# A change to a kernel

A Trainium2 kernel in raw Bass. Each change is traced through the code before it is run; then its result is given, and at the end why.

## The inputs

From the reference program:

~~~python
D_MODEL = 1024
BATCH = 1
SEQ = 1024
DEPTH = 1
N_META = 16
D_INNER = 2 * D_MODEL
D_ATTN = D_INNER // 4
D_CONV = D_INNER // 4
D_SSM = D_INNER // 2
ATTN_HEADS = 4
ATTN_QK_DIM = D_ATTN // (2 * ATTN_HEADS)
ATTN_V_DIM = 2 * ATTN_QK_DIM
SCONV_WIDTH = 3
SSM_HEAD_DIM = 64
SSM_HEADS = D_SSM // SSM_HEAD_DIM
SSM_GROUPS = 4
SSM_STATE = 128
SSM_CONV_WIDTH = 4
SSM_CONV_DIM = D_SSM + 2 * SSM_GROUPS * SSM_STATE
CHUNK = 128
N_PAD = CHUNK - N_META
NORM_EPS = 1e-5
MASK_VALUE = -1e30
IN_SPLIT_SIZES = (D_ATTN, D_ATTN, D_ATTN, D_ATTN,
                  D_CONV, D_CONV, D_CONV, D_CONV,
                  D_SSM, SSM_CONV_DIM, SSM_HEADS)
N_IN = sum(IN_SPLIT_SIZES)
IN_SPLIT_POINTS = tuple(int(s) for s in np.cumsum(IN_SPLIT_SIZES)[:-1])
kernel_name = "hybrid_diffattn_shortconv_ssd_meta"
_drawn_inputs = setup_inputs
def setup_inputs(seed: int = 0) -> dict:
    key = jax.random.key(seed)
    ks = jax.random.split(key, 16)
    nrm = jax.random.normal
    dt0 = jnp.exp(jax.random.uniform(ks[11], (DEPTH, SSM_HEADS), minval=math.log(1e-3), maxval=math.log(1e-1)))
    return {
        "x": nrm(ks[0], (BATCH, SEQ, D_MODEL), jnp.float32),
        "meta_tokens": nrm(ks[1], (N_META, D_MODEL), jnp.float32),
        "norm_w": 1.0 + 0.02 * nrm(ks[2], (DEPTH, D_MODEL), jnp.float32),
        "w_in": nrm(ks[3], (DEPTH, D_MODEL, N_IN), jnp.float32) * D_MODEL ** -0.5,
        "w_out": nrm(ks[4], (DEPTH, D_INNER, D_MODEL), jnp.float32) * D_INNER ** -0.5,
        "attn_lambda": 0.1 * nrm(ks[5], (DEPTH, 4, ATTN_QK_DIM), jnp.float32),
        "attn_norm_w": 1.0 + 0.02 * nrm(ks[6], (DEPTH, ATTN_V_DIM), jnp.float32),
        "sconv_w": nrm(ks[7], (DEPTH, SCONV_WIDTH, D_CONV), jnp.float32) * SCONV_WIDTH ** -0.5,
        "ssm_conv_w": nrm(ks[8], (DEPTH, SSM_CONV_WIDTH, SSM_CONV_DIM), jnp.float32) * SSM_CONV_WIDTH ** -0.5,
        "ssm_conv_b": 0.02 * nrm(ks[9], (DEPTH, SSM_CONV_DIM), jnp.float32),
        "ssm_a_log": jnp.log(jax.random.uniform(ks[10], (DEPTH, SSM_HEADS), minval=1.0, maxval=16.0)),
        "ssm_dt_bias": dt0 + jnp.log(-jnp.expm1(-dt0)),
        "ssm_d": 1.0 + 0.02 * nrm(ks[12], (DEPTH, SSM_HEADS), jnp.float32),
        "ssm_norm_w": 1.0 + 0.02 * nrm(ks[13], (DEPTH, D_SSM), jnp.float32),
        "final_norm_w": 1.0 + 0.02 * nrm(ks[14], (D_MODEL,), jnp.float32),
    }
def setup_inputs(seed=0):
    import zlib
    import numpy as np
    out = dict(_drawn_inputs(seed))
    spreads = {}
    factors = {'norm_w': 2.699,
     'attn_lambda': 23.9,
     'attn_norm_w': 64.0,
     'ssm_conv_b': 29.152,
     'ssm_d': 64.0,
     'ssm_norm_w': 39.976,
     'final_norm_w': 8.251}
    for name, (base, spread) in spreads.items():
        noise = np.random.default_rng([zlib.crc32(name.encode()), seed]).standard_normal(out[name].shape)
        drawn = base * np.exp(spread * noise) if base else spread * noise
        out[name] = __import__('jax').numpy.asarray(drawn.astype(out[name].dtype))
    for name, factor in factors.items():
        out[name] = (out[name] * factor).astype(out[name].dtype)
    return out
~~~

## The kernel

This version passes the check below. Parts that the changes do not touch are left out, as marked.

~~~python
import math
from contextlib import ExitStack
import numpy as np
import concourse.bass as bass
from concourse import mybir
F32 = mybir.dt.float32
F32R = mybir.dt.float32r
BF16 = mybir.dt.bfloat16
ALU = mybir.AluOpType
ACT = mybir.ActivationFunctionType
AX = mybir.AxisListType
P = 128
D = 1024
T = 1024
META = 16
L = META + T
PIECES = 3
PW = 348
LP = PIECES * PW
KD = D // P
HEADS = 4
QK = 64
QB = T // P
CH = QB + 1
SH = 16
R = SH // HEADS
HD = 64
GW = R * HD
XB = 4
OB = 4
XT = D // P
KO = 2 * D // P
HALF = D // 2
EPS = 1e-5
LAM_INIT = 0.8 - 0.6 * math.exp(-0.3 * 0)
MASK = -1e30
O_TOP = 2.0 ** 64
C_Q, C_K, C_V, C_G, C_CB, C_CC, C_CH, C_GC = (512 * n for n in range(8))
C_Z, C_XS, C_B, C_C, C_DT = 4096, 5120, 6144, 6656, 7168
TILES = [(C_Q, P), (C_K, P), (C_V, P), (C_G, P), (C_XS, GW), (C_XS + P, GW), (C_B, P), (C_C, P),
         (C_Z, GW), (C_Z + P, GW), (C_CB, P), (C_CC, P), (C_CH, P), (C_GC, P)]
NT = len(TILES)
(TQ, TK, TV, TG, TXS0, TXS1, TB, TC, TZ0, TZ1, TCB, TCC, TCH, TGC) = range(NT)
SHARED = (TZ1, TCB)
PZ = TZ0 * PIECES
PPI = (NT - 2) * PIECES + QB
def first_piece(t):
    return min(t, TZ0) * PIECES if t <= TZ1 else PZ + QB + (t - TCB) * PIECES
def tile_of(p):
    return divmod(p, PIECES) if p < PZ else (TCB + (p - PZ - QB) // PIECES, (p - PZ - QB) % PIECES)
R_CW, R_CB, R_SW, R_SN, R_NW, R_AN, R_END = 0, 64, 80, 92, 100, 108, 109
# ... lines 52 to 77 left out
    def pieces(n):
        for _ in range(n):
            at = len(done)
            if at in beside:
                out.append((beside[at], 0, 1))
            out.extend(units[at])
            done.append(at)
    done = []
# ... lines 86 to 109 left out
def schedule(last):
    out = []
    def add(name, arg=0, d=0):
        if not (last and d):
            out.append((name, arg, d))
    def ahead(name, t, d):
        add(name, t % NT, d + t // NT)
    def filler(units, slots):
        state = [0, 0.0]
        def fill(weight=1.0):
            state[1] += weight
            while state[0] < len(units) and state[0] < len(units) * state[1] / slots - 1e-9:
                emit(units[state[0]])
                state[0] += 1
        return fill
    def emit(unit):
        for name, arg, d in unit:
            if name in ("load", "split"):
                ahead(name, arg, d)
            else:
                add(name, arg, d)
# ... lines 131 to 190 left out
    for c in range(1, CH + 3):
        f = [slots[c - 1] * w for w in SCAN_SPLIT]
        if c < CH:
            add("chunk", c)
        if 1 <= c - 2 < CH:
            add("norm", c - 2)
        fill(f[0])
        if c - 1 < CH:
            add("scan", c - 1)
            if 0 < c < CH - 1:
# ... lines 201 to 208 left out
            add("out_y", 0)
            add("out_y", 1)
            add("out_begin")
    add("store_ssm")
    if last:
        for unit in tail:
            emit(unit)
# ... lines 216 to 220 left out
PAUSE = 4
ATT_SPLIT = (.3, .3, .4)
SCAN_SPLIT = (.2, .6, .2)
ATT_FILL = (1.5, 1.5, 2, 2, 2, 2, 2.5, 2.5, 1)
SCAN_FILL = (1,) * 8 + (1.5, 1.5, 0)
LAST_FILL = (1,) * 9 + (0, 0)
BODY = schedule(False)
LAST = schedule(True)
AHEAD = ahead()
DVE_OWN = 82
class Chain:
    def __init__(self, sem, per):
        self.sem, self.per, self.base, self.n, self.before = sem, per, 0, 0, None
    def begin(self, i):
        if self.before is None:
            self.before = self.n
        self.base, self.n = self.before + i * self.per, 0
    def end(self):
        assert self.n == self.per, self.n
    def __call__(self, eng, ins):
        self.n += 1
        ins.then_inc(self.sem, 1)
        eng.wait_ge(self.sem, self.base + self.n)
def tiles_of(tc):
    return -(-(min((tc + 1) * PW, L) - META) // P) + 1
def token_cols(c):
    return (0, META) if c == 0 else (META + P * (c - 1), META + P * c)
def build(nc, x, meta_tokens, norm_w, w_in, w_out, attn_lambda, attn_norm_w, sconv_w, ssm_conv_w,
          ssm_conv_b, ssm_a_log, ssm_dt_bias, ssm_d, ssm_norm_w, final_norm_w, out, y_dram, acum_dram):
# ... lines 250 to 253 left out
    with ExitStack() as ctx:
        def sb(name, shape, dt=F32):
            return ctx.enter_context(nc.sbuf_tensor(name, shape, dt))
        def sem(name):
            return ctx.enter_context(nc.semaphore(name))
        u_hi = sb("u_hi", [P, KD, LP], F32R)
        u_lo = sb("u_lo", [P, KD, LP], F32R)
        w_raw = sb("w_raw", [P, 2, KD, P])
        w_hi = sb("w_hi", [P, 2, KD, P], F32R)
        w_lo = sb("w_lo", [P, 2, KD, P], F32R)
        work = sb("work", [P, 12528])
        taken = [0]
        def part(n):
            taken[0] += n
            return work[:, taken[0] - n:taken[0]]
        q_map = [part(LP), part(LP)]
        k_t = part(LP)
        v_t = part(LP)
        gate = part(LP)
        prob_flat = part(2 * L)
        prob = [prob_flat[:, 0:L], prob_flat[:, L:2 * L]]
        z_n = prob_flat[:, 0:QB * GW].rearrange("p (c n) -> p c n", c=QB)
# ... lines 276 to 279 left out
        b_t, c_t = bc_flat[:, 0:LP], bc_flat[:, LP:2 * LP]
        dt_rows = bc_flat[0:SH, 0:CH * P]
        raw = part(3 + LP)
        y_raw = work[:, 0:OB * T].rearrange("p (b n) -> p b n", b=OB)
        h_res = work[:, OB * T:OB * T + QB * D].rearrange("p (t d) -> p t d", t=QB)
        assert OB * T <= 4 * LP and OB * T + QB * D <= taken[0] <= 12528
        y_hi = u_hi[:, :, :].rearrange("p k n -> p (k n)")[:, 0:OB * T].rearrange("p (b n) -> p b n", b=OB)
        y_lo = u_lo[:, :, :].rearrange("p k n -> p (k n)")[:, 0:OB * T].rearrange("p (b n) -> p b n", b=OB)
        wo_raw = w_raw[:, :, :, :].rearrange("p b k n -> p (b k n)").rearrange("p (b n) -> p b n", b=OB)
        wo_hi = w_hi[:, :, :, :].rearrange("p b k n -> p (b k n)").rearrange("p (b n) -> p b n", b=OB)
        wo_lo = w_lo[:, :, :, :].rearrange("p b k n -> p (b k n)").rearrange("p (b n) -> p b n", b=OB)
        th_tile = sb("th_tile", [P, LP])
        th_piece = sb("th_piece", [P, 2, PW])
        v_blk = sb("v_blk", [P, QB, P])
        a_t = sb("a_t", [P, QB, P])
        conv_b_s = sb("conv_b_s", [P, LP])
        conv_u = sb("conv_u", [P, 2 + LP])
        conv_g = sb("conv_g", [P, LP])
        conv_y = sb("conv_y", [P, T])
        w_fin = conv_y[:, :]
        acum_b = sb("acum_b", [P, 2, R, P])
        lm_buf = sb("lm_buf", [P, 3 + LP])
# ... lines 302 to 313 left out
        y_n = sb("y_n", [P, 2, GW])
        a_meta = sb("a_meta", [META, P])
        o_squares = sb("o_squares", [P, P])
        ys = sb("ys", [P, 2, T])
        ident = sb("ident", [P, P])
        ident_b = sb("ident_b", [P, P], BF16)
        mask_b = sb("mask_b", [P, P], BF16)
# ... lines 321 to 330 left out
        par_sn = sb("par_sn", [P, 2])
# ... lines 332 to 346 left out
        def few(n):
            used[0] += n
            assert used[0] <= 128
            return small[:, used[0] - n:used[0]]
# ... lines 351 to 369 left out
        ps = ctx.enter_context(nc.psum_tensor("ps", [P, 8, 512], F32))
        pb = [ps[:, 0, :], ps[:, 1, :]]
        s_ps = ps[:, 2:5, :].rearrange("p b n -> p (b n)")
        t_ps = [ps[:, 5, :], ps[:, 6, :]]
        o_ps = ps[:, 7, :]
# ... lines 375 to 377 left out
        yt_ps = ps[:, 7, :]
# ... lines 379 to 418 left out
        piece_done = sem("piece_done")
        bank_free = [sem("bank_free0"), sem("bank_free1")]
# ... lines 421 to 424 left out
        v_tr = sem("v_tr")
        v_blk_ok = sem("v_blk_ok")
        v_meta_ok = sem("v_meta_ok")
        s_done = sem("s_done")
        max_ok = sem("max_ok")
        exp_ok = sem("exp_ok")
        mix_ok = sem("mix_ok")
        a_tr = sem("a_tr")
# ... lines 433 to 442 left out
        attn_st = sem("attn_st")
        convg_ok = sem("convg_ok")
        convg_st = sem("convg_st")
# ... lines 446 to 461 left out
        y_n_ok = sem("y_n_ok")
        y_tr = sem("y_tr")
        ys_ok = sem("ys_ok")
        ssm_st = sem("ssm_st")
        yw_in = [sem(f"yw_in{b}") for b in range(OB)]
        y_hi_ok = sem("y_hi_ok")
        wo_hi_ok = sem("wo_hi_ok")
# ... lines 469 to 485 left out
                  o_sq, out_k, piece_done, raw_free, s_done, scan_done, seg_ok, state_ok, v_tr,
                  w_lo_ok, wo_lo_ok, x_free, xdd_ok, y_gated, y_lo_ok, y_tr, ys_ok, z_ms_ok,
                  *bank_free]
        primed_dma = [attn_st, convg_st, ssm_st]
        block = ctx.enter_context(nc.Block())
        @block.sync
        def _(eng):
            def load_x(r):
                if r >= XB:
                    eng.wait_ge(x_tr, r - XB + 1)
                n = META if r == 0 else P
                src = meta_tokens if r == 0 else x_rows[(r - 1) * P:r * P, :]
                eng.dma_start(x_buf[r % XB][0:n, 0:D], src).then_inc(x_in[r % XB], 16)
            for guard in primed:
                eng.sem_inc(guard, 1)
# ... lines 501 to 520 left out
            def load_out(half, k, b):
                eng.dma_start(y_raw[:, b, :], y_dram[bass.ds(k * P, P), :]).then_inc(yw_in[b], 16)
                eng.dma_start(wo_raw[:, b, :], w_out_rows[bass.ds(k * P, P), half * HALF:(half + 1) * HALF]).then_inc(yw_in[b], 16)
            def iteration(i, steps):
                for step, a, d in steps:
                    it = i + d
                    if step == "load":
# ... lines 528 to 530 left out
                        else:
                            eng.wait_ge(w_lo_ok, it * NT + a + 1)
                        eng.dma_start(w_raw[:, a % 2, :, :], w_in_t[:, :, bass.ds(it * by + at, P)]).then_inc(w_in_ok[a % 2], 16)
                    elif step == "x_load":
                        load_x(a)
# ... lines 536 to 538 left out
                    elif step == "store_attn":
                        eng.wait_ge(attn_ok, it * QB + QB + 1)
                        eng.dma_start(y_dram[bass.ds(it * P, P), :], gate[:, META:L]).then_inc(attn_st, 16)
                    elif step == "conv" and a == 4:
                        eng.wait_ge(convg_ok, it + 2)
                        eng.dma_start(y_dram[bass.ds(it * P + HEADS * P, P), :], conv_y[:, :]).then_inc(convg_st, 16)
                    elif step == "decay":
                        eng.wait_ge(seg_ok, it * QB + max(a - 2, 0) + 1)
                        eng.dma_start(acum_b[:, a % 2, :, :],
                                      acum_dram[bass.ds(it * R, R), a * P:(a + 1) * P].partition_broadcast(P)).then_inc(acum_in[a % 2], 16)
                    elif step == "store_ssm":
                        eng.wait_ge(ys_ok, it * QB + QB + 1)
                        for t in range(2):
                            eng.dma_start(y_dram[bass.ds(it * GW + (2 * HEADS + t) * P, P), :], ys[:, t, :]).then_inc(ssm_st, 16)
                    elif step == "out_load":
                        eng.wait_ge(attn_st, 16 * HEADS + 16)
                        eng.wait_ge(s_done, HEADS * 2 * QB + 1)
                        eng.wait_ge(v_tr, HEADS + 1)
                        eng.wait_ge(w_lo_ok, HEADS * NT + 2)
# ... lines 558 to 563 left out
            def load_group(half, g):
                for b in range(OB):
                    n = half * KO + OB * g + b
                    eng.wait_ge(y_lo_ok, n - OB + 2)
                    eng.wait_ge(wo_lo_ok, n - OB + 2)
                    load_out(half, OB * g + b, b)
            eng.wait_ge(convg_st, 16 * HEADS + 16)
            eng.wait_ge(ssm_st, 32 * HEADS + 16)
            eng.wait_ge(scan_done, HEADS * CH + 1)
            eng.wait_ge(g_ok, HEADS * QB + 1)
            eng.dma_start(w_fin, final_norm_w.partition_broadcast(P)).then_inc(x_res, 16)
            with eng.Fori(1, KO // OB) as g:
                load_group(0, g)
                eng.dma_start(h_res[:, bass.ds(2 * g - 2, 2), :], x_tiles[:, bass.ds(2 * g - 2, 2), :]).then_inc(x_res, 16)
            eng.dma_start(h_res[:, QB - 2:QB, :], x_tiles[:, QB - 2:QB, :]).then_inc(x_res, 16)
            with eng.Fori(0, KO // OB) as g:
                load_group(1, g)
            for t in range(QB):
                eng.wait_ge(f_ok, t + 1)
                eng.wait_ge(f0_ok, t + 1)
                eng.dma_start(out_rows[t * P:(t + 1) * P, :], h_res[:, t, :]).then_inc(out_st, 16)
            eng.wait_ge(out_st, 16 * QB)
        @block.gpsimd
        def _(eng):
# ... lines 588 to 605 left out
            def power(n, to, of, rows_=P):
                return eng.tensor_tensor(to[0:rows_, n:n + 1], of[0:rows_, n:n + 1], m_half[0:rows_, :], ALU.pow)
            def low_w(n, b):
                eng.wait_ge(wo_hi_ok, n + 1)
                eng.tensor_tensor(wo_lo[:, b, :], wo_raw[:, b, :], wo_hi[:, b, :].bitcast(F32), ALU.subtract).then_inc(wo_lo_ok, 1)
            def iteration(i, steps):
                for step, a, d in steps:
                    it = i + d
                    if step == "split":
                        eng.wait_ge(w_hi_ok, it * NT + a + 1)
                        ks = slice(0, KD // 2 if a in SHARED else KD)
                        eng.tensor_tensor(w_lo[:, a % 2, ks, :], w_raw[:, a % 2, ks, :],
                                          w_hi[:, a % 2, ks, :].bitcast(F32), ALU.subtract).then_inc(w_lo_ok, 1)
                    elif step == "x_power":
                        eng.wait_ge(x_ms, a + 1)
                        power(a % XB, rs, ms, META if a == 0 else P).then_inc(x_rs, 1)
                    elif step == "w_dt":
                        eng.wait_ge(wd_hi_ok, 1)
                        eng.tensor_tensor(wd_lo[:, :, :], w_dt, wd_hi[:, :, :].bitcast(F32), ALU.subtract).then_inc(wd_lo_ok, 1)
                    elif step == "x_low":
                        ca, cb = token_cols(a)
                        src = (k_t, v_t)[a % 2][:, 0:KD * (cb - ca)].rearrange("p (k n) -> p k n", k=KD)
                        eng.wait_ge(u_hi_ok, a + 1)
                        ks = slice(0, KD // 2)
                        eng.tensor_tensor(u_lo[:, ks, ca:cb], src[:, ks], u_hi[:, ks, ca:cb].bitcast(F32), ALU.subtract).then_inc(u_lo_ok, 1)
                    elif step == "o_norm":
                        eng.wait_ge(o_ms_ok, it * QB + a + 2)
                        power(0, o_rs, o_ms).then_inc(o_rs_ok, 1)
                    elif step == "chunk" and a < CH - 1:
                        n = META if a == 0 else P
                        eng.wait_ge(xdt_ok, it * CH + a + 1)
                        eng.wait_ge(scan_done, it * CH + max(a - 1, 0) + 1)
                        eng.tensor_tensor(xdd[0:n, a % 2, :].rearrange("p (r d) -> p r d", r=R),
                                          xdt[0:n, a % 2, :].rearrange("p (r d) -> p r d", r=R),
# ... lines 640 to 661 left out
        def _(eng):
            def high_y(n, b):
                eng.wait_ge(yw_in[b], (n - b) * (32 // OB) + 32)
                eng.copy(y_hi[:, b, :], y_raw[:, b, :]).then_inc(y_hi_ok, 1)
            def high_w(n, b):
                eng.wait_ge(yw_in[b], (n - b) * (32 // OB) + 32)
                eng.copy(wo_hi[:, b, :], wo_raw[:, b, :]).then_inc(wo_hi_ok, 1)
            def iteration(i, steps):
                for step, a, d in steps:
                    it = i + d
                    if step == "split":
# ... lines 673 to 675 left out
                        if a >= 2 or steps is not AHEAD:
                            eng.wait_ge(piece_done, free + 1)
                        eng.copy(w_hi[:, b, :, :], w_raw[:, b, :, :]).then_inc(w_hi_ok, 1)
                    elif step == "x_square":
                        n = META if a == 0 else P
                        at = a % XB
                        eng.wait_ge(x_in[at], 16 * (a // XB + 1))
                        if a >= XB:
                            eng.wait_ge(x_ms, a - XB + 1)
                        if a > 0:
                            eng.wait_ge(x_sq, a)
                        eng.activation(th_tile[0:n, 0:D], x_buf[at][0:n, 0:D], ACT.Square, accum_out=ss[0:n, at:at + 1]).then_inc(x_sq, 1)
                    elif step == "w_dt":
                        eng.wait_ge(params_in, 80)
                        eng.copy(wd_hi[:, :, :], w_dt).then_inc(wd_hi_ok, 1)
                    elif step == "x_high":
                        ca, cb = token_cols(a)
                        src = (k_t, v_t)[a % 2][:, 0:KD * (cb - ca)].rearrange("p (k n) -> p k n", k=KD)
                        eng.wait_ge(u_prod, a + 1)
                        eng.copy(u_hi[:, :, ca:cb], src).then_inc(u_hi_ok, 1)
                    elif step == "lambda":
                        eng.wait_ge(lam_sum, 1)
# ... lines 698 to 700 left out
                    elif step == "dt":
                        eng.wait_ge(dt_x, 1)
                        eng.activation(sp[:, 1, :], sp[:, 0, :], ACT.Abs).then_inc(dt_e, 1)
                        eng.wait_ge(dt_e, 1)
                        eng.activation(sp[:, 2, :], sp[:, 1, :], ACT.Exp, scale=-1.0).then_inc(dt_e, 1)
                    elif step == "dt_stat":
                        eng.wait_ge(stat_x, 1)
# ... lines 708 to 710 left out
                    elif step == "piece":
                        t, tc = tile_of(a)
                        cols = slice(tc * PW, (tc + 1) * PW)
                        src = pb[a % 2][:, 0:PW]
                        if t not in (TK, TCH):
                            eng.wait_ge(piece_done, it * PPI + a + 2)
                        if t == TQ:
                            eng.wait_ge(s_done, it * 2 * QB + 1)
                            eng.mul(q_map[0][0:QK, cols], src[0:QK, :], QK ** -0.5)
                            eng.mul(q_map[1][QK:P, cols], src[QK:P, :], QK ** -0.5).then_inc(bank_free[a % 2], 1)
                        elif t == TV:
                            eng.wait_ge(v_tr, it + 1)
                            eng.copy(v_t[:, cols], src).then_inc(bank_free[a % 2], 1)
                        elif t == TCB:
                            eng.wait_ge(convg_ok, it + 1)
                            eng.copy(conv_b_s[:, cols], src).then_inc(bank_free[a % 2], 1)
                        elif t == TCC:
                            eng.wait_ge(convg_ok, it + 1)
                            eng.copy(conv_u[:, 2 + tc * PW:2 + (tc + 1) * PW], src).then_inc(bank_free[a % 2], 1)
                        elif t in (TG, TGC):
                            eng.activation(th_piece[:, a % 2, :], src, ACT.Tanh, scale=0.5).then_inc(th_ok, 1)
                        elif TXS0 <= t <= TC:
                            eng.wait_ge(raw_free, it * 4 + t - TXS0 + 1)
                            if t == TXS1:
                                eng.wait_ge(scan_done, it * CH + 1)
                            eng.copy(raws[(t - TXS0) % 2][:, 3 + tc * PW:3 + (tc + 1) * PW], src).then_inc(bank_free[a % 2], 1)
                    elif step == "gate_taps":
                        n = a - TXS0
                        eng.wait_ge(raw_free, it * 4 + n + 3)
                        dst = (xs[:, 0, :], xs[:, 1, :], b_t, c_t)[n]
                        eng.wait_ge(conv_ok, it * 4 + n + 1)
                        eng.activation(th_tile[:, :], dst, ACT.Tanh, scale=0.5).then_inc(thc_ok, 1)
                    elif step == "turn_v":
                        eng.wait_ge(v_blk_ok, it + 1)
# ... lines 745 to 769 left out
                    elif step == "z":
                        p = PZ + a - 1
                        eng.wait_ge(piece_done, it * PPI + p + 2)
                        eng.activation(th_piece[:, p % 2, 0:GW], pb[p % 2][:, 0:GW], ACT.Tanh, scale=0.5).then_inc(zth_ok, 1)
                    elif step == "norm":
                        n = it * QB + a
                        eng.wait_ge(y_gated, n + 1)
                        eng.wait_ge(z_ms_ok, n)
                        eng.activation(th_tile[:, 0:GW], y_n[:, a % 2, :], ACT.Square, accum_out=z_ss[:, a % 2:a % 2 + 1]).then_inc(z_sq, 1)
                        eng.wait_ge(z_rs_ok, n)
                        eng.activation(y_n[:, a % 2, :], y_n[:, a % 2, :], ACT.Copy, scale=z_rs[:, a % 2:a % 2 + 1]).then_inc(y_n_ok, 1)
                    elif step == "ssm_out":
                        n = it * QB + a
                        eng.wait_ge(y_tr, n + 1)
                        if a == 1:
                            eng.wait_ge(ssm_st, it * 32 + 16)
                        for t in range(2):
                            ins = eng.activation(ys[:, t, (a - 1) * P:a * P], yt_ps[:, t * P:(t + 1) * P], ACT.Copy, scale=par_sn[:, t:t + 1])
                        ins.then_inc(ys_ok, 1)
                    elif step == "out_w":
                        eng.wait_ge(piece_done, HEADS * PPI + 1 - (PIECES if a < 2 else 0))
                        high_w(a, a)
                    elif step == "out_y":
                        eng.wait_ge(piece_done, HEADS * PPI + 1)
                        high_y(a, a)
            iteration(-1, AHEAD)
# ... lines 796 to 820 left out
            def finish(t):
                eng.wait_ge(f_rs_ok, t + 1)
                eng.wait_ge(hw_ok, t + 1)
                eng.activation(h_res[:, t, 0:HALF], h_res[:, t, 0:HALF], ACT.Copy, scale=f_rs[:, t:t + 1]).then_inc(f0_ok, 1)
            for t in range(QB):
                n = QB + t
                eng.wait_ge(h_ok, n + 1)
                eng.wait_ge(f_sq, n)
                eng.activation(th_tile[:, 0:HALF], h_res[:, t, HALF:D], ACT.Square, accum_out=f_ss[:, n:n + 1]).then_inc(f_sq, 1)
                if t > 0:
                    finish(t - 1)
            finish(QB - 1)
        @block.vector
        def _(eng):
            own = dve_own
            own(eng, eng.memset(raw[:, 0:3], 0.0))
            own(eng, eng.memset(conv_u[:, 0:2], 0.0))
            eng.memset(q_map[0][QK:P, :], 0.0)
            own(eng, eng.memset(q_map[1][0:QK, :], 0.0))
            eng.memset(dt_rows[:, META:P], 0.0)
            eng.wait_ge(consts, 8)
            own(eng, eng.tensor_copy(ident_b[:, :], ident[:, :]))
            def low_y(n, b):
                eng.wait_ge(y_hi_ok, n + 1)
                eng.tensor_tensor(y_lo[:, b, :], y_raw[:, b, :], y_hi[:, b, :].bitcast(F32), ALU.subtract).then_inc(y_lo_ok, 1)
            def iteration(i, steps):
                for step, a, d in steps:
# ... lines 848 to 851 left out
                    elif step == "x_mean":
# ... lines 853 to 855 left out
                        if a >= XB:
                            eng.wait_ge(x_rs, a - XB + 1)
                        eng.tensor_scalar(ms[0:n, at:at + 1], ss[0:n, at:at + 1], 1.0 / D, EPS, ALU.mult, ALU.add).then_inc(x_ms, 1)
                    elif step == "x_scale":
                        n = META if a == 0 else P
                        at = a % XB
                        eng.wait_ge(x_rs, a + 1)
                        eng.tensor_scalar(x_buf[at][0:n, 0:D], x_buf[at][0:n, 0:D], rs[0:n, at:at + 1], None, ALU.mult).then_inc(x_n, 1)
                    elif step == "x_prod":
                        ca, cb = token_cols(a)
                        n = cb - ca
                        dst = (k_t, v_t)[a % 2][:, 0:KD * n].rearrange("p (k n) -> p k n", k=KD)
                        eng.wait_ge(x_tr, a + 1)
                        if a >= 2:
                            eng.wait_ge(u_lo_ok, a - 1)
                            eng.wait_ge(u_lo2_ok, a - 1)
                        eng.tensor_tensor(dst, u_ps[a % 2].rearrange("p (k n) -> p k n", k=KD)[:, :, 0:n],
                                          par[:, R_NW:R_AN].unsqueeze(2).to_broadcast([P, KD, n]), ALU.mult).then_inc(u_prod, 1)
                    elif step == "x_low2":
                        ca, cb = token_cols(a)
                        src = (k_t, v_t)[a % 2][:, 0:KD * (cb - ca)].rearrange("p (k n) -> p k n", k=KD)
                        eng.wait_ge(u_hi_ok, a + 1)
                        ks = slice(KD // 2, KD)
                        eng.tensor_tensor(u_lo[:, ks, ca:cb], src[:, ks], u_hi[:, ks, ca:cb].bitcast(F32), ALU.subtract).then_inc(u_lo2_ok, 1)
                    elif step == "lambda":
                        own(eng, eng.tensor_scalar(a_norm[:, :], par[:, R_AN:R_END], 0.5 * (1.0 - LAM_INIT), None, ALU.mult))
# ... lines 882 to 885 left out
                    elif step == "lambda_out":
# ... lines 887 to 889 left out
                        eng.wait_ge(lam_pe, 1)
                        eng.tensor_copy(n_lam[:, :], o_ps[:, 0:1]).then_inc(lam_ok, 1)
                        eng.wait_ge(lam_ok, 1)
                    elif step == "dt_piece":
# ... lines 894 to 957 left out
                    elif step == "piece":
                        t, tc = tile_of(a)
                        cols = slice(tc * PW, (tc + 1) * PW)
                        src = pb[a % 2][:, 0:PW]
                        done = bank_free[a % 2]
                        if t == TK:
                            eng.wait_ge(piece_done, it * PPI + a + 2)
                            eng.wait_ge(s_done, it * 2 * QB + 1)
                            eng.tensor_copy(k_t[:, cols], src).then_inc(done, 1)
                        elif t == TG:
                            eng.wait_ge(attn_st, it * 16 + 16)
                            eng.wait_ge(th_ok, it * 6 + tc + 1)
                            eng.scalar_tensor_tensor(gate[:, cols], th_piece[:, a % 2, :], 1.0, src, ALU.add, ALU.mult).then_inc(done, 1)
                        elif t == TCH:
                            eng.wait_ge(piece_done, it * PPI + a + 2)
                            eng.wait_ge(bank_free[(a - PIECES) % 2], it * (PPI // 2) + (a - PIECES) // 2 + 2)
                            c2 = slice(2 + tc * PW, 2 + (tc + 1) * PW)
                            eng.tensor_tensor(conv_u[:, c2], src, conv_u[:, c2], ALU.mult).then_inc(done, 1)
                        elif t == TGC:
                            eng.wait_ge(th_ok, it * 6 + 3 + tc + 1)
                            eng.scalar_tensor_tensor(conv_g[:, cols], th_piece[:, a % 2, :], 1.0, src, ALU.add, ALU.mult).then_inc(done, 1)
                    elif step == "taps":
                        t, j = a
# ... lines 981 to 1114 left out
            def add_bank(half, t):
                eng.wait_ge(out_bank, half * QB + t + 1)
                h = h_res[:, t, half * HALF:(half + 1) * HALF]
                eng.tensor_tensor(h, ps[:, t, :], h, ALU.add).then_inc(h_ok, 1)
# ... lines 1119 to 1135 left out
            def finish(t):
                eng.wait_ge(f_rs_ok, t + 1)
                eng.scalar_tensor_tensor(h_res[:, t, HALF:D], h_res[:, t, HALF:D], f_rs[:, t:t + 1], w_fin[:, HALF:D], ALU.mult, ALU.mult).then_inc(f_ok, 1)
# ... lines 1139 to 1149 left out
        def _(eng):
            def turn(dst, src, n=P):
                return eng.transpose(dst, src, ident[0:n, 0:n])
            eng.wait_ge(consts, 8)
            def project(dst, m, cols, wh, wl, ks=range(KD)):
                terms = [(wh, u_hi), (wh, u_lo), (wl, u_hi)]
                for k in ks:
                    for n, (w, u) in enumerate(terms):
                        ins = eng.matmul(dst, w[:, k, 0:m], u[:, k, cols], start=(k == 0 and n == 0), stop=(k == KD - 1 and n == 2))
                return ins
            def multiply(n, b, t, first, last):
                terms = [(y_hi, wo_hi), (y_hi, wo_lo), (y_lo, wo_hi)]
                for m, (y, w) in enumerate(terms):
                    ins = eng.matmul(ps[:, t, :], y[:, b, t * P:(t + 1) * P], w[:, b, :], start=(first and m == 0),
                                     stop=(last and m == 2), skip_group_check=True)
                return ins
            def out_tile(n, b, half, first, banks=range(QB)):
                eng.wait_ge(y_lo_ok, n + 2)
                eng.wait_ge(wo_lo_ok, n + 2)
                for t in banks:
                    if first and half == 1:
                        eng.wait_ge(h_ok, t + 1)
                    ins = multiply(n, b, t, first, False)
                if banks[-1] == QB - 1:
                    ins.then_inc(out_k, 1)
            def iteration(i, steps):
                for step, a, d in steps:
# ... lines 1177 to 1233 left out
                    elif step == "turn_v":
                        for b in range(2):
                            eng.wait_ge(bank_free[b], it * (PPI // 2) + (PIECES * (TV + 1) + 1 - b) // 2 + 1)
                        eng.wait_ge(ys_ok, it * QB + 1)
                        eng.wait_ge(state_ok, it * (CH - 1) + 1)
                        eng.wait_ge(y_gated, it * QB + 1)
                        for n in range(QB):
                            turn(t_ps[n // 4][:, (n % 4) * P:(n % 4 + 1) * P], v_t[:, META + n * P:META + (n + 1) * P])
                        turn(o_ps[0:META, 0:P], v_t[:, 0:META]).then_inc(v_tr, 1)
                    elif step == "scores":
                        s, m = a
                        n = it * 2 * QB + 2 * s + m
                        if (s, m) == (0, 0):
                            for b in range(2):
                                eng.wait_ge(bank_free[b], it * (PPI // 2) + PIECES * (TK + 1) // 2 + 1)
                            eng.wait_ge(x_free, it * CH + 1)
                            eng.wait_ge(y_gated, it * QB + 1)
                        eng.wait_ge(exp_ok, n + 1)
                        qa, qb = token_cols(s + 1)
                        q = q_map[m][:, qa:qb]
                        for at in range(0, (s + 1) * P, 512):
                            w = min(512, (s + 1) * P - at)
                            last = at + w == (s + 1) * P
                            eng.matmul(s_ps[:, at:at + w], q, k_t[:, META + at:META + at + w], start=True, stop=not last)
                            if last:
                                eng.matmul(s_ps[:, s * P:(s + 1) * P], ident_b[:, :], mask_b[:, :], start=False, stop=True)
                        eng.matmul(s_ps[:, (s + 1) * P:(s + 1) * P + META], q, k_t[:, 0:META], start=True, stop=True).then_inc(s_done, 1)
                    elif step == "turn":
                        eng.wait_ge(mix_ok, it * QB + a + 2)
                        if a == 0:
# ... lines 1264 to 1266 left out
                        eng.wait_ge(a_m_ok, it * QB + a + 1)
                        eng.wait_ge(attn_ok, it * QB + a + 1)
                        for n in range(a + 1):
                            turn(t_ps[n // 4][:, (n % 4) * P:(n % 4 + 1) * P], prob[0][:, n * P:(n + 1) * P])
                        turn(o_ps[0:META, 0:P], prob[0][:, (a + 1) * P:(a + 1) * P + META]).then_inc(a_tr, 1)
                    elif step == "values":
                        eng.wait_ge(a_t_ok, it * QB + a + 2)
                        eng.wait_ge(a_m_ok, it * QB + a + 2)
                        for n in range(a + 1):
                            eng.matmul(o_ps[:, P:2 * P], a_t[:, n, :], v_blk[:, n, :], start=(n == 0), stop=False)
                        eng.matmul(o_ps[:, P:2 * P], a_meta[:, :], v_meta, start=False, stop=True).then_inc(o_done, 1)
                    elif step == "attn_out":
                        eng.wait_ge(o_n_ok, it * QB + a + 1)
                        turn(o_ps[:, 2 * P:3 * P], o_n).then_inc(o_tr, 1)
                    elif step == "chunk":
                        n = META if a == 0 else P
# ... lines 1283 to 1358 left out
_INS = ["x", "meta_tokens", "norm_w", "w_in", "w_out", "attn_lambda", "attn_norm_w", "sconv_w", "ssm_conv_w",
        "ssm_conv_b", "ssm_a_log", "ssm_dt_bias", "ssm_d", "ssm_norm_w", "final_norm_w"]
def kernel(**inputs):
# ... lines 1362 to 1365 left out
    for name in _INS:
        a = np.ascontiguousarray(inputs[name])
        arrays[f"in_{name}"] = a
        args.append(nc.dram_tensor(f"in_{name}", a.shape, mybir.dt.from_np(a.dtype), kind="ExternalInput").ap())
    args.append(nc.dram_tensor("out_0", (1, T, D), F32, kind="ExternalOutput").ap())
    args.append(nc.dram_tensor("y_scratch", (2 * D, T), F32, kind="Internal").ap())
    args.append(nc.dram_tensor("acum_scratch", (SH, CH * P), F32, kind="Internal").ap())
# ... lines 1373 to 1376 left out
~~~

## The check

Each version is built for the chip and then run in the instruction-level simulator with its race detector on. The run must end, and the outputs must be finite and agree with the reference within bounds. A version can fail by a data race, a semaphore race, a deadlock, NaN or inf, wrong values, a read of memory that it has not written, or a refusal by the build. The simulator fills memory that was never written with NaN and refuses most reads of bytes that still belong to an earlier tile. The race detector takes semaphore waits and drains, with what follows from them, as order. Queue order serves between TensorE's matmuls and transposes, except in the row-tile case below; on another engine it does not order a compute instruction's write after an earlier compute instruction's read, whatever the distance. It also counts as data races, when nothing orders them, two engines on one PSUM bank and 32-partition quadrant, reads included; two matmuls from different row tiles of one tiling mode into one bank and quadrant; and two Pool instructions in which different Q7 cores both read or both write the same 16 partitions, the cores being counted from each operand's start partition. A wait on an engine's compute instruction covers its earlier compute instructions. Most reads of SBUF or PSUM bytes last written under another tensor's name are refused, padding included.

## Change 1, to the kernel above

~~~diff
--- before.py
+++ after.py
@@ -194,6 +194,8 @@
             add("chunk", c)
         if 1 <= c - 2 < CH:
             add("norm", c - 2)
+        if 1 <= c - 3 < CH:
+            add("store_ssm", c - 3)
         fill(f[0])
         if c - 1 < CH:
             add("scan", c - 1)
@@ -209,7 +211,7 @@
             add("out_y", 0)
             add("out_y", 1)
             add("out_begin")
-    add("store_ssm")
+    add("store_ssm", CH - 1)
     if last:
         for unit in tail:
             emit(unit)
@@ -243,6 +245,9 @@
         eng.wait_ge(self.sem, self.base + self.n)
 def tiles_of(tc):
     return -(-(min((tc + 1) * PW, L) - META) // P) + 1
+def query_cols(tc):
+    lo, hi = max(tc * PW, META), min((tc + 1) * PW, L)
+    return slice(lo - tc * PW, hi - tc * PW), slice(lo - META, hi - META)
 def token_cols(c):
     return (0, META) if c == 0 else (META + P * (c - 1), META + P * c)
 def build(nc, x, meta_tokens, norm_w, w_in, w_out, attn_lambda, attn_norm_w, sconv_w, ssm_conv_w,
@@ -261,13 +266,16 @@
         w_raw = sb("w_raw", [P, 2, KD, P])
         w_hi = sb("w_hi", [P, 2, KD, P], F32R)
         w_lo = sb("w_lo", [P, 2, KD, P], F32R)
-        work = sb("work", [P, 12528])
+        q_hl = sb("q_hl", [P, 4, T], F32R)
+        k_hl = sb("k_hl", [P, 2, LP], F32R)
+        work = sb("work", [P, 9392])
         taken = [0]
         def part(n):
             taken[0] += n
             return work[:, taken[0] - n:taken[0]]
-        q_map = [part(LP), part(LP)]
-        k_t = part(LP)
+        q_hi = [q_hl[:, 0, :], q_hl[:, 1, :]]
+        q_lo = [q_hl[:, 2, :], q_hl[:, 3, :]]
+        k_st = [k_hl[:, 0, :], k_hl[:, 1, :]]
         v_t = part(LP)
         gate = part(LP)
         prob_flat = part(2 * L)
@@ -280,9 +288,9 @@
         b_t, c_t = bc_flat[:, 0:LP], bc_flat[:, LP:2 * LP]
         dt_rows = bc_flat[0:SH, 0:CH * P]
         raw = part(3 + LP)
-        y_raw = work[:, 0:OB * T].rearrange("p (b n) -> p b n", b=OB)
-        h_res = work[:, OB * T:OB * T + QB * D].rearrange("p (t d) -> p t d", t=QB)
-        assert OB * T <= 4 * LP and OB * T + QB * D <= taken[0] <= 12528
+        y_raw = q_hl[:, :, :].bitcast(F32)
+        h_res = work[:, 0:QB * D].rearrange("p (t d) -> p t d", t=QB)
+        assert OB == 4 and QB * D <= taken[0] <= 9392
         y_hi = u_hi[:, :, :].rearrange("p k n -> p (k n)")[:, 0:OB * T].rearrange("p (b n) -> p b n", b=OB)
         y_lo = u_lo[:, :, :].rearrange("p k n -> p (k n)")[:, 0:OB * T].rearrange("p (b n) -> p b n", b=OB)
         wo_raw = w_raw[:, :, :, :].rearrange("p b k n -> p (b k n)").rearrange("p (b n) -> p b n", b=OB)
@@ -290,11 +298,11 @@
         wo_lo = w_lo[:, :, :, :].rearrange("p b k n -> p (b k n)").rearrange("p (b n) -> p b n", b=OB)
         th_tile = sb("th_tile", [P, LP])
         th_piece = sb("th_piece", [P, 2, PW])
-        v_blk = sb("v_blk", [P, QB, P])
-        a_t = sb("a_t", [P, QB, P])
         conv_b_s = sb("conv_b_s", [P, LP])
+        v_blk = conv_b_s[:, 0:QB * P].rearrange("p (n k) -> p n k", n=QB)
         conv_u = sb("conv_u", [P, 2 + LP])
         conv_g = sb("conv_g", [P, LP])
+        a_t = conv_g[:, 0:QB * P].rearrange("p (n k) -> p n k", n=QB)
         conv_y = sb("conv_y", [P, T])
         w_fin = conv_y[:, :]
         acum_b = sb("acum_b", [P, 2, R, P])
@@ -314,7 +322,7 @@
         y_n = sb("y_n", [P, 2, GW])
         a_meta = sb("a_meta", [META, P])
         o_squares = sb("o_squares", [P, P])
-        ys = sb("ys", [P, 2, T])
+        ys = sb("ys", [P, 2, 2, P])
         ident = sb("ident", [P, P])
         ident_b = sb("ident_b", [P, P], BF16)
         mask_b = sb("mask_b", [P, P], BF16)
@@ -425,6 +433,7 @@
         v_tr = sem("v_tr")
         v_blk_ok = sem("v_blk_ok")
         v_meta_ok = sem("v_meta_ok")
+        qk_hi_ok = sem("qk_hi_ok")
         s_done = sem("s_done")
         max_ok = sem("max_ok")
         exp_ok = sem("exp_ok")
@@ -462,7 +471,7 @@
         y_n_ok = sem("y_n_ok")
         y_tr = sem("y_tr")
         ys_ok = sem("ys_ok")
-        ssm_st = sem("ssm_st")
+        ssm_st = [sem("ssm_st0"), sem("ssm_st1")]
         yw_in = [sem(f"yw_in{b}") for b in range(OB)]
         y_hi_ok = sem("y_hi_ok")
         wo_hi_ok = sem("wo_hi_ok")
@@ -486,7 +495,7 @@
                   o_sq, out_k, piece_done, raw_free, s_done, scan_done, seg_ok, state_ok, v_tr,
                   w_lo_ok, wo_lo_ok, x_free, xdd_ok, y_gated, y_lo_ok, y_tr, ys_ok, z_ms_ok,
                   *bank_free]
-        primed_dma = [attn_st, convg_st, ssm_st]
+        primed_dma = [attn_st, convg_st, *ssm_st]
         block = ctx.enter_context(nc.Block())
         @block.sync
         def _(eng):
@@ -547,9 +556,10 @@
                         eng.dma_start(acum_b[:, a % 2, :, :],
                                       acum_dram[bass.ds(it * R, R), a * P:(a + 1) * P].partition_broadcast(P)).then_inc(acum_in[a % 2], 16)
                     elif step == "store_ssm":
-                        eng.wait_ge(ys_ok, it * QB + QB + 1)
-                        for t in range(2):
-                            eng.dma_start(y_dram[bass.ds(it * GW + (2 * HEADS + t) * P, P), :], ys[:, t, :]).then_inc(ssm_st, 16)
+                        eng.wait_ge(ys_ok, it * QB + a + 1)
+                        b = (a - 1) % 2
+                        to = y_dram[bass.ds(it * GW + 2 * HEADS * P, GW), (a - 1) * P:a * P].rearrange("(t p) n -> p t n", p=P)
+                        eng.dma_start(to, ys[:, b, :, :]).then_inc(ssm_st[b], 16)
                     elif step == "out_load":
                         eng.wait_ge(attn_st, 16 * HEADS + 16)
                         eng.wait_ge(s_done, HEADS * 2 * QB + 1)
@@ -568,7 +578,8 @@
                     eng.wait_ge(wo_lo_ok, n - OB + 2)
                     load_out(half, OB * g + b, b)
             eng.wait_ge(convg_st, 16 * HEADS + 16)
-            eng.wait_ge(ssm_st, 32 * HEADS + 16)
+            for b in range(2):
+                eng.wait_ge(ssm_st[b], 16 * (QB // 2) * HEADS + 16)
             eng.wait_ge(scan_done, HEADS * CH + 1)
             eng.wait_ge(g_ok, HEADS * QB + 1)
             eng.dma_start(w_fin, final_norm_w.partition_broadcast(P)).then_inc(x_res, 16)
@@ -624,7 +635,7 @@
                         eng.tensor_tensor(wd_lo[:, :, :], w_dt, wd_hi[:, :, :].bitcast(F32), ALU.subtract).then_inc(wd_lo_ok, 1)
                     elif step == "x_low":
                         ca, cb = token_cols(a)
-                        src = (k_t, v_t)[a % 2][:, 0:KD * (cb - ca)].rearrange("p (k n) -> p k n", k=KD)
+                        src = (gate, v_t)[a % 2][:, 0:KD * (cb - ca)].rearrange("p (k n) -> p k n", k=KD)
                         eng.wait_ge(u_hi_ok, a + 1)
                         ks = slice(0, KD // 2)
                         eng.tensor_tensor(u_lo[:, ks, ca:cb], src[:, ks], u_hi[:, ks, ca:cb].bitcast(F32), ALU.subtract).then_inc(u_lo_ok, 1)
@@ -690,7 +701,7 @@
                         eng.copy(wd_hi[:, :, :], w_dt).then_inc(wd_hi_ok, 1)
                     elif step == "x_high":
                         ca, cb = token_cols(a)
-                        src = (k_t, v_t)[a % 2][:, 0:KD * (cb - ca)].rearrange("p (k n) -> p k n", k=KD)
+                        src = (gate, v_t)[a % 2][:, 0:KD * (cb - ca)].rearrange("p (k n) -> p k n", k=KD)
                         eng.wait_ge(u_prod, a + 1)
                         eng.copy(u_hi[:, :, ca:cb], src).then_inc(u_hi_ok, 1)
                     elif step == "lambda":
@@ -712,12 +723,17 @@
                         t, tc = tile_of(a)
                         cols = slice(tc * PW, (tc + 1) * PW)
                         src = pb[a % 2][:, 0:PW]
-                        if t not in (TK, TCH):
+                        if t != TCH:
                             eng.wait_ge(piece_done, it * PPI + a + 2)
                         if t == TQ:
                             eng.wait_ge(s_done, it * 2 * QB + 1)
-                            eng.mul(q_map[0][0:QK, cols], src[0:QK, :], QK ** -0.5)
-                            eng.mul(q_map[1][QK:P, cols], src[QK:P, :], QK ** -0.5).then_inc(bank_free[a % 2], 1)
+                            of, to = query_cols(tc)
+                            eng.mul(q_hi[0][0:QK, to], src[0:QK, of], QK ** -0.5)
+                            eng.mul(q_hi[1][QK:P, to], src[QK:P, of], QK ** -0.5).then_inc(qk_hi_ok, 1)
+                        elif t == TK:
+                            eng.wait_ge(s_done, it * 2 * QB + 1)
+                            eng.copy(k_st[0][0:QK, cols], src[0:QK, :])
+                            eng.copy(k_st[1][QK:P, cols], src[QK:P, :]).then_inc(qk_hi_ok, 1)
                         elif t == TV:
                             eng.wait_ge(v_tr, it + 1)
                             eng.copy(v_t[:, cols], src).then_inc(bank_free[a % 2], 1)
@@ -781,10 +797,10 @@
                     elif step == "ssm_out":
                         n = it * QB + a
                         eng.wait_ge(y_tr, n + 1)
-                        if a == 1:
-                            eng.wait_ge(ssm_st, it * 32 + 16)
+                        b = (a - 1) % 2
+                        eng.wait_ge(ssm_st[b], it * 16 * (QB // 2) + 16 * ((a - 1) // 2) + 16)
                         for t in range(2):
-                            ins = eng.activation(ys[:, t, (a - 1) * P:a * P], yt_ps[:, t * P:(t + 1) * P], ACT.Copy, scale=par_sn[:, t:t + 1])
+                            ins = eng.activation(ys[:, b, t, :], yt_ps[:, t * P:(t + 1) * P], ACT.Copy, scale=par_sn[:, t:t + 1])
                         ins.then_inc(ys_ok, 1)
                     elif step == "out_w":
                         eng.wait_ge(piece_done, HEADS * PPI + 1 - (PIECES if a < 2 else 0))
@@ -835,8 +851,8 @@
             own = dve_own
             own(eng, eng.memset(raw[:, 0:3], 0.0))
             own(eng, eng.memset(conv_u[:, 0:2], 0.0))
-            eng.memset(q_map[0][QK:P, :], 0.0)
-            own(eng, eng.memset(q_map[1][0:QK, :], 0.0))
+            eng.memset(q_lo[0][QK:P, :].bitcast(F32), 0.0)
+            own(eng, eng.memset(q_lo[1][0:QK, :].bitcast(F32), 0.0))
             eng.memset(dt_rows[:, META:P], 0.0)
             eng.wait_ge(consts, 8)
             own(eng, eng.tensor_copy(ident_b[:, :], ident[:, :]))
@@ -864,7 +880,7 @@
                     elif step == "x_prod":
                         ca, cb = token_cols(a)
                         n = cb - ca
-                        dst = (k_t, v_t)[a % 2][:, 0:KD * n].rearrange("p (k n) -> p k n", k=KD)
+                        dst = (gate, v_t)[a % 2][:, 0:KD * n].rearrange("p (k n) -> p k n", k=KD)
                         eng.wait_ge(x_tr, a + 1)
                         if a >= 2:
                             eng.wait_ge(u_lo_ok, a - 1)
@@ -873,7 +889,7 @@
                                           par[:, R_NW:R_AN].unsqueeze(2).to_broadcast([P, KD, n]), ALU.mult).then_inc(u_prod, 1)
                     elif step == "x_low2":
                         ca, cb = token_cols(a)
-                        src = (k_t, v_t)[a % 2][:, 0:KD * (cb - ca)].rearrange("p (k n) -> p k n", k=KD)
+                        src = (gate, v_t)[a % 2][:, 0:KD * (cb - ca)].rearrange("p (k n) -> p k n", k=KD)
                         eng.wait_ge(u_hi_ok, a + 1)
                         ks = slice(KD // 2, KD)
                         eng.tensor_tensor(u_lo[:, ks, ca:cb], src[:, ks], u_hi[:, ks, ca:cb].bitcast(F32), ALU.subtract).then_inc(u_lo2_ok, 1)
@@ -960,10 +976,19 @@
                         cols = slice(tc * PW, (tc + 1) * PW)
                         src = pb[a % 2][:, 0:PW]
                         done = bank_free[a % 2]
-                        if t == TK:
-                            eng.wait_ge(piece_done, it * PPI + a + 2)
-                            eng.wait_ge(s_done, it * 2 * QB + 1)
-                            eng.tensor_copy(k_t[:, cols], src).then_inc(done, 1)
+                        if t == TQ:
+                            of, to = query_cols(tc)
+                            eng.wait_ge(qk_hi_ok, it * 2 * PIECES + tc + 1)
+                            lo, up = slice(0, QK), slice(QK, P)
+                            eng.scalar_tensor_tensor(q_lo[0][lo, to], src[lo, of], QK ** -0.5, q_hi[0][lo, to].bitcast(F32), ALU.mult, ALU.subtract)
+                            eng.tensor_copy(q_hi[0][up, to], q_hi[0][lo, to].bitcast(F32))
+                            eng.scalar_tensor_tensor(q_lo[1][up, to], src[up, of], QK ** -0.5, q_hi[1][up, to].bitcast(F32), ALU.mult, ALU.subtract)
+                            eng.tensor_copy(q_hi[1][lo, to], q_hi[1][up, to].bitcast(F32)).then_inc(done, 1)
+                        elif t == TK:
+                            eng.wait_ge(qk_hi_ok, it * 2 * PIECES + PIECES + tc + 1)
+                            lo, up = slice(0, QK), slice(QK, P)
+                            eng.tensor_tensor(k_st[0][up, cols], src[lo, :], k_st[0][lo, cols].bitcast(F32), ALU.subtract)
+                            eng.tensor_tensor(k_st[1][lo, cols], src[up, :], k_st[1][up, cols].bitcast(F32), ALU.subtract).then_inc(done, 1)
                         elif t == TG:
                             eng.wait_ge(attn_st, it * 16 + 16)
                             eng.wait_ge(th_ok, it * 6 + tc + 1)
@@ -1249,15 +1274,17 @@
                             eng.wait_ge(x_free, it * CH + 1)
                             eng.wait_ge(y_gated, it * QB + 1)
                         eng.wait_ge(exp_ok, n + 1)
-                        qa, qb = token_cols(s + 1)
-                        q = q_map[m][:, qa:qb]
-                        for at in range(0, (s + 1) * P, 512):
-                            w = min(512, (s + 1) * P - at)
-                            last = at + w == (s + 1) * P
-                            eng.matmul(s_ps[:, at:at + w], q, k_t[:, META + at:META + at + w], start=True, stop=not last)
-                            if last:
-                                eng.matmul(s_ps[:, s * P:(s + 1) * P], ident_b[:, :], mask_b[:, :], start=False, stop=True)
-                        eng.matmul(s_ps[:, (s + 1) * P:(s + 1) * P + META], q, k_t[:, 0:META], start=True, stop=True).then_inc(s_done, 1)
+                        qs = slice(s * P, (s + 1) * P)
+                        diag, nk = META + s * P, META + (s + 1) * P
+                        for at in range(0, nk, 512):
+                            end = min(at + 512, nk)
+                            masked = end > diag
+                            eng.matmul(s_ps[:, at:end], q_hi[m][:, qs], k_st[m][:, at:end], start=True, stop=False)
+                            ins = eng.matmul(s_ps[:, at:end], q_lo[m][:, qs], k_st[m][:, at:end], start=False, stop=not masked)
+                            if masked:
+                                a0 = max(at, diag)
+                                ins = eng.matmul(s_ps[:, a0:end], ident_b[:, :], mask_b[:, a0 - diag:end - diag], start=False, stop=True)
+                        ins.then_inc(s_done, 1)
                     elif step == "turn":
                         eng.wait_ge(mix_ok, it * QB + a + 2)
                         if a == 0:
@@ -1267,8 +1294,8 @@
                         eng.wait_ge(a_m_ok, it * QB + a + 1)
                         eng.wait_ge(attn_ok, it * QB + a + 1)
                         for n in range(a + 1):
-                            turn(t_ps[n // 4][:, (n % 4) * P:(n % 4 + 1) * P], prob[0][:, n * P:(n + 1) * P])
-                        turn(o_ps[0:META, 0:P], prob[0][:, (a + 1) * P:(a + 1) * P + META]).then_inc(a_tr, 1)
+                            turn(t_ps[n // 4][:, (n % 4) * P:(n % 4 + 1) * P], prob[0][:, META + n * P:META + (n + 1) * P])
+                        turn(o_ps[0:META, 0:P], prob[0][:, 0:META]).then_inc(a_tr, 1)
                     elif step == "values":
                         eng.wait_ge(a_t_ok, it * QB + a + 2)
                         eng.wait_ge(a_m_ok, it * QB + a + 2)
~~~

### Trace

1. The hunks, in order.
 - schedule: `add("store_ssm", c - 3)` inside the scan loop, `add("store_ssm", CH - 1)` after it.
 - `query_cols` is new.
 - SBUF: new F32R `q_hl` [P,4,T] and `k_hl` [P,2,LP]; `work` shrinks to 9392; `q_map` and `k_t` go; `y_raw` becomes a view of `q_hl`; `h_res` starts at column 0 of `work`.
 - `v_blk` becomes a view of `conv_b_s`, `a_t` of `conv_g`, `ys` becomes [P,2,2,P].
 - Semaphores: `qk_hi_ok` is new; `ssm_st` becomes two.
 - sync: per-chunk store, new final waits.
 - `x_low`, `x_high`, `x_prod`, `x_low2`: `gate` replaces `k_t`.
 - ACT and DVE: Q/K pieces split into high and low parts; `ssm_out`; memsets of `q_lo`.
 - PE: scores in hi/lo terms with meta keys first; `turn` shifted by META.

2. Store steps. `CH = QB + 1` = 9, so `for c in range(1, CH + 3)` runs c = 1..11. The guard `1 <= c - 3 < CH` gives: c=3 none; c=4 stores a=1; c=7 stores a=4; c=10 stores a=7; c=11 stores a=8. After the loop, `add("store_ssm", CH - 1)` stores a=8 again. Is there a filter? `add` only tests `last and d`, and d is 0, so both entries are appended. Lines 201 to 208 are left out, but the `add` shown appends on both calls. Each iteration therefore has nine stores, a=8 twice.

3. The duplicate on the sync queue. Both wait `ys_ok >= it * QB + 8 + 1`, the same level, so the second wait orders nothing further. Both then run `eng.dma_start(to, ys[:, b, :, :]).then_inc(ssm_st[b], 16)` with b = 7 % 2 = 1 and the same `to`: rows it*256+1024 onwards, columns 896 to 1024 of `y_dram`. Does anything separate the two writes? Another sync step between them could wait on something, but a direct wait for the first store's completion would be on `ssm_st[1]`, and the shown sync waits on `ssm_st` come only after all iterations. An ACT wait on `ssm_st[1]` at 16·5 = 80 belongs to the next iteration's a=2 step. The Trainium skill states that two DMAs through one engine or queue are not ordered, and that only the completion semaphore orders them. So two DMAs write the same DRAM bytes without order, in iteration 0 already.

4. Counts of `ssm_st[1]`. It is primed with 16, assuming `primed_dma` adds 16 as the constants imply. ACT waits in iteration 0: a=2 needs 16, a=4 needs 32, a=6 needs 48, a=8 needs 64, each matched by one earlier store. The stores of a=8 then bring 80 and 96. In iteration 1, a=2 waits 80: the two stores in flight share the semaphore, and partial increments of both can meet it. The Trainium skill warns that with two DMAs on one semaphore the wait can pass before the first has landed. ACT could then overwrite `ys[:, 1]` while a store still reads it. The excess grows by 16 per iteration. The final wait of 16·4·4+16 = 272 can also be met early: the real total is 16+80·4 = 336. `ssm_st[0]` has four stores, 64 per iteration, and agrees.

5. Q and K pieces. `query_cols`: tc=0 gives source 16:348, target 0:332; tc=1 gives 0:348 and 332:680; tc=2 gives 0:344 and 680:1024. All queries are covered once. ACT increments `qk_hi_ok` six times per iteration; DVE waits it*6+tc+1 and it*6+3+tc+1, which match. The bank is read by ACT, then by DVE after that wait, then released by `.then_inc(done, 1)`, one increment per piece as before. Could ACT overwrite operands still in use? It waits `s_done >= it * 2 * QB + 1`, and scores waits both `bank_free`, so PE reads and the preceding DVE accesses are covered.

6. Values of the scores. m=0: `q_hi[0]` holds the high part in both halves, `k_st[0]` holds k high below and k low above, and `q_lo[0]` is zero above by the memset. The sum is hi·hi + hi·lo + lo·hi; m=1 mirrors it. Trips: s=0 has nk=144, one chunk, mask at 16:144. s=3 has nk=528, diag=400: chunk 0:512 masks 400:512 with mask columns 0:112, chunk 512:528 takes columns 112:128. s=7 ends at 1040 with a 16-wide chunk and diag=912. Each chunk is one bank, with one start. `turn` moves to META + n*P and 0:META, consistent with the new order. Operands of each DVE instruction start in the same quadrant (both inputs lower or both upper), and only one comes from PSUM.

7. Are the F32R operands legal? The low and high values are written to F32R outputs; the zeros go through `bitcast(F32)`. Whether the builder objects to such a memset is not settled by the text; the Trainium skill does not say. Zero is exact in either form. This stays a small risk of refusal.

8. Space and `work`. Net per-partition change: -3136 + 6184 - 2048 - 1536 words, a decrease of 536. `h_res` needs 8192 columns, below 9392. It covers `v_t` and `gate` at the front; `out_load` already waits `v_tr` and `attn_st`. `y_raw` over `q_hl` follows `eng.wait_ge(s_done, HEADS * 2 * QB + 1)`, which covers all score reads.

9. `gate` as staging. The last even chunk, a=8, leaves Pool, ACT and DVE reads of `gate`. TG pieces write it after `th_ok`, which follows PE projections that consume `u_hi` and `u_lo` of all tokens (TQ with tc=2 comes first). Closed, as far as the left-out PE waits hold.

10. `v_blk` over `conv_b_s`, `a_t` over `conv_g`. TCB and TGC pieces follow the z pieces, and z uses `prob_flat`, so they come after attention; `piece_done` from in-order PE covers the value reads. The reverse order, conv reads before the next `v_blk` write, rests on left-out conv lines; PE's `turn_v` waits `y_gated` and `bank_free`, which may cover DVE reads. Open, not counted.

11. Weighing. The doubled store of chunk 8 follows from printed lines: c=11 gives 8 and the trailing line gives 8. It produces unordered writes to the same DRAM bytes on any schedule in iteration 0, before the ambiguous wait at 80 in iteration 1. A semaphore race is the second candidate, should the detector not count the repeated DRAM write. The forecast is a data race.

Verdict before the run: it fails with a data race (chance of passing: 9 in 100).

### Result

The version failed with a data race.

~~~text
RaceCondition: Single-core race (core 0)
WRITE(y_scratch) without proper synchronization with prior op WRITE(y_scratch) that updates ssm_st1 to 80, but this WRITE only waited on ssm_st1 >= 64. Both are SDMA packets (numbered per (queue, engine) ring, over the whole run, in the order their producers registered them): prior is packets on HWDGE queue of SP (qSPDynamicHW) engines 0,1,2,3,4,5,6,7,8,9,10,11,12,13,14,15 (#57 on engine 0); current is packets on HWDGE queue of SP (qSPDynamicHW) engines 0,1,2,3,4,5,6,7,8,9,10,11,12,13,14,15 (#58 on engine 0): same ring (engine 0), but no packet from #57 up to (not including) #58 carries DMB or [cut]
Prior Instruction I-394 :  SP DMACopy out=[dt.float32@y_scratch_set:R[SP_tmp_392][[1024, 128], [131072, 2], [1, 128]], R64[SP_bcreg1_lo:SP_bcreg1_hi]] in=[dt.float32@ys_set+256:[[512, 128], [128, 2], [1, 128]], R64[SP_bcreg1_lo:SP_bcreg1_hi]] queue=qSPDynamicHW mode=Copy oob_is_err=True cce_op=AluOpType.bypass single_packet=False ant_dge_precooked=True  update:S[ssm_st1]+=16
Current Instruction I-396 :  SP DMACopy wait:S[ys_ok]>=R[SP_tmp_197] out=[dt.float32@y_scratch_set:R[SP_tmp_392][[1024, 128], [131072, 2], [1, 128]], R64[SP_bcreg1_lo:SP_bcreg1_hi]] in=[dt.float32@ys_set+256:[[512, 128], [128, 2], [1, 128]], R64[SP_bcreg1_lo:SP_bcreg1_hi]] queue=qSPDynamicHW mode=Copy oob_is_err=True cce_op=AluOpType.bypass single_packet=False ant_dge_precooked=True  update:S[ssm_st1]+=16
~~~

## Trying a fix

Steps 2 and 3 found this fault. The two WRITE(y_scratch) with the same `ys_set+256` source are the two stores of chunk 8: I-394 brings `ssm_st1` to 80, and I-396 follows only the 64. Chunk 8 must be stored once; offset 4 keeps the trailing store.

~~~diff
--- before.py
+++ after.py
@@ -195,6 +195,6 @@
         if 1 <= c - 2 < CH:
             add("norm", c - 2)
-        if 1 <= c - 3 < CH:
-            add("store_ssm", c - 3)
+        if 1 <= c - 4 < CH:
+            add("store_ssm", c - 4)
         fill(f[0])
         if c - 1 < CH:
~~~

The loop now stores chunks 1 to 7 at c = 5 to 11, and the trailing line stores chunk 8. Each semaphore gets 64 per iteration, so 272 is exact. A store still stands before `ssm_out` of the chunk two later if that likely follows `norm`. The main risks are the left-out readers behind `conv_b_s` and `conv_g`, and the new F32R scores, which this race may have hidden. Passing is more likely than not. Chance of passing: 76 in 100.

The patched version passed the check.

The pass confirms that storing each chunk once clears the race, with the final count of 272; the patched version was not run on a chip. The patch cures the fault and keeps the per-chunk stores. Against a guard at offset 3 it gives up one loop trip of earliness for chunks 1 to 7. The forecast's place of `ssm_out` after `norm` was a guess at left-out lines. Keeping offset 3 and dropping the trailing `add("store_ssm", CH - 1)` would also store each chunk once (not run).

## Why change 1 failed

The rule is the Trainium skill's, on its DMA page: one queue does not order two DMAs' writes, and only the first one's full completion count does. Before the change, a single `add("store_ssm")` per iteration issued two DMAs to disjoint rows of `y_dram`, so no bytes were written twice and no order between them was needed.

On a chip the reported pair would write equal bytes as long as both have read `ys[:, 1]` before the next iteration's `ssm_out` of chunk 2 rewrites it; that step's wait for 80 can be met before the second store has finished reading. The extra 16 per iteration exposes later waits too: in iteration 1, chunk 4's wait for 96 is already met by the duplicate, so `ys` could be overwritten under chunk 2's store (not run).

The trace in hindsight. The forecast before the first run was right. Step 2's enumeration of c, giving chunk 8 twice, decided it, and step 3 named the exact pair. Step 4 has one slip: "each matched by one earlier store". Chunk 2's 16 is the priming alone, and chunks 4, 6 and 8 need one, two and three stores in total. Its later counts, 80, 96, 272 and 336, recount correctly. Its second fault, early waits on `ssm_st[1]`, goes with the duplicate: each semaphore of the patched version gains 64 per iteration.

Step 3 relied on no `ssm_st` wait in left-out sync lines; the message bears that out. Steps 9 and 10 also leaned on left-out waits. The patched version keeps the memset of step 7, the staging in `gate` of step 9 and the aliases of step 10, so its pass settles all three under the check.

To carry over. When a once-per-iteration store is split into per-chunk stores, enumerate the loop's guard through its last trip and compare it with any trailing call; a repeated DMA to the same bytes must be ordered after the first one's completion, for example by a wait on its full completion count.
